# A change to a kernel

A Trainium2 kernel in raw Bass. Each change is traced through the code before it is run; then its result is given, and at the end why.

## The inputs

From the reference program:

~~~python
D_MODEL = 1024
BATCH = 1
SEQ = 512
DEPTH = 4
CHUNK = 64
N_MIXERS = 3
EPS = 1e-6
N_FOX = (DEPTH + 2) // 3
N_S5 = (DEPTH + 1) // 3
N_POOL = DEPTH // 3
FOX_HEADS = 16
FOX_HEAD_DIM = D_MODEL // FOX_HEADS
Q_BLOCK = 128
FOX_IN = 3 * D_MODEL + FOX_HEADS
FORGET_BIAS_CENTER = 3.0
S5_GROUP = 16
S5_GROUPS = D_MODEL // S5_GROUP
S5_STATE = 64
S5_DT_MIN = 1e-3
S5_DT_MAX = 1e-1
POOL_WINDOWS = (2, 4, 8, 16)
POOL_GROUPS = len(POOL_WINDOWS)
POOL_WIDTH = D_MODEL // POOL_GROUPS
D_FF = -(-8 * D_MODEL // (3 * 256)) * 256
F32 = jnp.float32
DEPTH_2 = 2
MLA_HEADS = 8
QK_NOPE_DIM = 64
QK_ROPE_DIM = 32
V_HEAD_DIM = 64
Q_LORA_RANK = 256
KV_LORA_RANK = 128
QK_HEAD_DIM = QK_NOPE_DIM + QK_ROPE_DIM
D_ATTN = MLA_HEADS * V_HEAD_DIM
ROPE_THETA = 10000.0
SSD_HEADS = 8
SSD_HEAD_DIM = 64
SSD_GROUPS = 2
SSD_STATE = 128
CONV_WIDTH = 4
CHUNK_2 = 128
D_SSD = SSD_HEADS * SSD_HEAD_DIM
D_CONV = D_SSD + 2 * SSD_GROUPS * SSD_STATE
D_MIX = D_ATTN + D_SSD
N_MOD = 6
def setup_inputs(seed=0):
    out = dict(first_inputs(seed))
    for name, value in second_inputs(seed + 1).items():
        if name != "x":
            out[name + "_2"] = value
    return out
def setup_inputs(seed=0):
    import zlib
    import numpy as np
    out = dict(_drawn_inputs(seed))
    spreads = {}
    factors = {'s5_a_re': 8.0,
     'pool_b': 8.0,
     'norm2_w_2': 2.722,
     'b_ada_2': 3.353,
     'q_a_norm_w_2': 8.0,
     'kv_a_norm_w_2': 8.0,
     'q_nope_norm_w_2': 8.0,
     'q_pe_norm_w_2': 8.0,
     'k_nope_norm_w_2': 8.0,
     'k_pe_norm_w_2': 8.0,
     'conv_b_2': 8.0,
     'd_skip_2': 3.04,
     'ssd_norm_w_2': 3.938}
    for name, (base, spread) in spreads.items():
        noise = np.random.default_rng([zlib.crc32(name.encode()), seed]).standard_normal(out[name].shape)
        drawn = base * np.exp(spread * noise) if base else spread * noise
        out[name] = __import__('jax').numpy.asarray(drawn.astype(out[name].dtype))
    for name, factor in factors.items():
        out[name] = (out[name] * factor).astype(out[name].dtype)
    return out
~~~

## The kernel

This version passes the check below. Parts that the changes do not touch are left out, as marked.

~~~python
from contextlib import ExitStack, contextmanager
import numpy as np
# ... lines 3 to 8 stand in the diff
ACT = mybir.ActivationFunctionType
AX = mybir.AxisListType
P = 128
S = 512
ST = S // P
D = 1024
DK = D // P
FF = 2816
FK = FF // P
# ... lines 18 to 21 left out
MH = 8
NOPE, ROPE = 64, 32
QH = NOPE + ROPE
Q_LORA, KV_LORA = 256, 128
D_ZI = Q_LORA + KV_LORA + ROPE
D_XBC = D_ZI + 512
# ... lines 28 to 34 stand in the diff
class Count:
    def __init__(self, sem):
        self.sem = sem
        self.done = 0
# ... lines 39 to 44 stand in the diff
    b_turned c_turned bu_ready y_ready c_active mod_taken angles second_loaded sines conv_ready acs_ready
    cb_ready acsT_ready xdtd_ready bt_ready2 st_ready am_ready decay_ready xdt_ready l_ready sc_ready
    cth_ready y_gated ysq_ready cb_done bt_done last_spread dec_arg bc_ready bm_ready ysq_used e_ready yh_done
    a_ready rows_turned cd_ready xt_done st_done ystd_ready lsq_ready raw_taken lat_ready lv_taken stat_ready
    normed isq_ready rot_taken lsq_used raw_ready isq_used kpe_copied lv_done rot_done lstd_ready stat_std
    cos_done stat_spread ct_ready filled sq_ready sq_used std_ready h_scaled pair_taken half_ready out_taken
    x_loaded params_loaded turn_taken stored
""".split()
def due(n):
    return not isinstance(n, int) or n > 0
class Chain:
    def __init__(self, sem):
        self.sem, self.base, self.k = sem, 0, 0
    def __call__(self, eng, ins):
        self.k += 1
        ins.then_inc(self.sem, 1)
        eng.wait_ge(self.sem, self.base + self.k)
# ... lines 62 to 68 left out
        self.base, self.k = b + n * per, 0
def columns():
    at, n = {}, 0
    for name, rows in (("mix", 32), ("ffn", 32), ("final", 8), ("s5_d", 8), ("pool_b", 8), ("pool_s", 8)):
        at[name] = n
# ... lines 74 to 76 left out
        at[name] = n
        n += rows
    for name, rows in (("q_a", 4), ("kv_a", 2), ("conv_b", 16), ("ssd_n", 8), ("conv_w", 64), ("c", 8)):
        at[name] = n
# ... lines 81 to 83 left out
def shape_constants():
# ... lines 85 to 89 left out
    last = np.zeros((P, P))
    last[P - 1] = 1
    future = np.where(np.arange(P)[None, :] > np.arange(P)[:, None], BIG, 0)
    half = (np.arange(P)[:, None] // N5 == (np.arange(P)[None, :] % 32) // C5).astype(float)
# ... lines 94 to 100 left out
    parts = dict(gather=gather, ident=ident, rot=rot, last=last, future=future, past=future.T, half=half, rc=rc, inv=invc)
    at, n = {}, 0
    for k, v in parts.items():
        at[k] = (n, n + v.shape[1])
        n += v.shape[1]
    return at, np.concatenate(list(parts.values()), axis=1).astype(np.float32)
# ... lines 107 to 110 left out
    SPREAD[2 * _n + 1, _n, NOPE:] = 1
SPREAD = SPREAD.reshape(32, -1)
class Machine:
    def __init__(self, nc, ctx, d):
# ... lines 115 to 125 stand in the diff
        self.rstd = sb("rstd", [P, S])
        self.consts = sb("consts", [P, CONSTS.shape[1]])
        self.cols = sb("cols", [P, 384])
        self.mean_w = sb("mean_w", [P, P])
        self.ones = sb("ones", [P, P])
        self.identb = sb("identb", [P, P], BF16)
        self.futureb = sb("futureb", [P, P], BF16)
        self.pastb = sb("pastb", [P, P], BF16)
        self.eps = sb("eps", [P, 1])
        self.wdt = sb("wdt", [P, 2, DK, MH])
# ... lines 136 to 147 left out
        self.mod = sb("mod", [P, 2, 48])
        self.tok_v = self.act[:, 0:8, :].rearrange("p a s -> p (a s)").rearrange("p (t d) -> p t d", t=ST)
        self.tok_out = self.act[:, 8:16, :].rearrange("p a s -> p (a s)").rearrange("p (t d) -> p t d", t=ST)
        self.ps = ctx.enter_context(nc.psum_tensor("ps", [P, 8, S], F32))
        self.w_in = [ctx.enter_context(nc.semaphore(f"w_in{i}")) for i in range(2)]
        self.chunk_done = ctx.enter_context(nc.semaphore("chunk_done"))
        self.counts = {name: Count(ctx.enter_context(nc.semaphore(name))) for name in SEMAPHORES}
        self.sem = {name: c.sem for name, c in self.counts.items()}
# ... lines 156 to 161 left out
    def col(self, name, k):
        return self.cols[:, COL[name] + k:COL[name] + k + 1]
    def count(self, name):
        return self.counts[name]
    def at(self, name, n):
        return n + self.counts[name].done
    def loads(self, todo):
        def run(sp):
            for load, c0, j0, j1 in todo:
                if j1 - j0 >= 6:
                    n2 = (j1 - j0) // 2
# ... lines 173 to 179 left out
    def load_one(self, sp, load, c0, j, slot, wait):
        aps = load(j, self.w[slot])
        if wait:
            sp.wait_ge(self.chunk_done, j + (c0 - 1))
        for dst, src in aps:
            sp.dma_start(dst, src).then_inc(self.w_in[slot], 32 // len(aps))
def finish(m, **totals):
    for name, n in totals.items():
        m.count(name).done += n
class Stage:
    n = 0
    load = None
    def __init__(self, m):
        self.m = m
    def sync(self, e): pass
    def tensor(self, e): pass
    def vector(self, e): pass
    def scalar(self, e): pass
    def gpsimd(self, e): pass
    def end(self): pass
    def landed(self, pe, j, parity):
        if isinstance(j, int):
            pe.wait_ge(self.m.w_in[parity], 32 * ((self.c0 + j) // 2 + 1))
# ... lines 203 to 212 stand in the diff
                for u in range(2):
                    body((i, first + u))
        else:
            with chain.loop(eng, n2, per) as i:
                for u in range(2):
                    body((i, first + u))
        first += 2 * n2
    for j in range(first, n):
        body(j)
def val(j):
    return j if isinstance(j, int) else j[0] * 2 + j[1]
def par(j):
    return (j if isinstance(j, int) else j[1]) % 2
class Norm:
    def __init__(self, m, gain, shift=None):
        self.m, self.gain, self.shift = m, gain, shift
    def scalar(self, e):
        m, nc = self.m, self.m.nc
        sq_ready, sq_used, std_ready = m.count("sq_ready"), m.count("sq_used"), m.count("std_ready")
        for k in range(DK):
            if k >= 2:
                e.wait_ge(sq_used.sem, sq_used.at(k - 1))
            nc.scalar.activation(m.sq[:, k % 2, :], m.x[:, k, :], ACT.Square).then_inc(sq_ready.sem, 1)
        e.wait_ge(sq_used.sem, sq_used.at(DK))
        nc.scalar.activation(m.std[:], m.ps[:, 7, :], ACT.Sqrt, bias=m.eps[:, 0:1]).then_inc(std_ready.sem, 1)
        if self.shift:
            pre, h_ready = m.count("h_scaled"), m.count("h_ready")
            for k in range(DK):
                e.wait_ge(pre.sem, pre.at(k + 1))
                nc.scalar.activation(m.h[:, k, :], m.h[:, k, :], ACT.Identity, bias=self.shift(k)).then_inc(h_ready.sem, 1)
    def tensor(self, e):
        m, nc = self.m, self.m.nc
        sq_ready, sq_used = m.count("sq_ready"), m.count("sq_used")
        for k in range(DK):
            e.wait_ge(sq_ready.sem, sq_ready.at(k + 1))
            nc.tensor.matmul(m.ps[:, 7, :], m.mean_w[:], m.sq[:, k % 2, :], start=k == 0, stop=k == DK - 1).then_inc(sq_used.sem, 1)
    def vector(self, e):
        m, nc = self.m, self.m.nc
        std_ready = m.count("std_ready")
        out = m.count("h_scaled" if self.shift else "h_ready")
        e.wait_ge(std_ready.sem, std_ready.at(1))
        m.dve(e, nc.vector.reciprocal(m.rstd[:], m.std[:]))
        for k in range(DK):
            nc.vector.scalar_tensor_tensor(self.dst(k), m.x[:, k, :], self.gain(k), m.rstd[:], ALU.mult, ALU.mult).then_inc(out.sem, 1)
    def dst(self, k):
        return self.m.h[:, k, :]
    def end(self):
        finish(self.m, sq_ready=DK, sq_used=DK, std_ready=1, h_ready=DK)
        if self.shift:
            finish(self.m, h_scaled=DK)
class GateUp(Stage):
    def __init__(self, m, w, width, norm, glu=False):
        super().__init__(m)
        self.wt, self.width, self.norm, self.glu = w, width, norm, glu
        self.n = width // 256
        self.rhs = m.h
        self.src = w.rearrange("(k p) n -> p k n", p=P)
    def load(self, j, slot):
        v = slot[:, 0:DK * 512].rearrange("p (k g n) -> p k g n", k=DK, g=2)
        return [(v[:, :, g, :], self.src[:, :, bass.ds(j * 256 + g * self.width, 256)]) for g in range(2)]
    def tensor(self, e):
        m, nc = self.m, self.m.nc
        h_ready, taken = m.count("h_ready"), m.count("pair_taken")
        if self.norm:
            self.norm.tensor(e)
        def chunk(j):
            slot = (self.c0 + par(j)) % 2
            self.landed(e, j, slot)
            if not (isinstance(j, int) and j < 2):
                e.wait_ge(taken.sem, val(j) + (taken.done - 1))
            v = m.w[slot][:, 0:DK * 512].rearrange("p (k b n) -> p k b n", k=DK, b=4)
            for k in range(DK):
                if self.norm and isinstance(j, int) and j == 0:
                    e.wait_ge(h_ready.sem, h_ready.at(k + 1))
                for b in range(4):
                    last = nc.tensor.matmul(m.ps[:, par(j) * 4 + b, :], v[:, k, b, :], m.h[:, k, :], start=k == 0, stop=k == DK - 1)
            last.then_inc(m.chunk_done, 1)
        pairs(e, self.n, 1, chunk)
    def scalar(self, e):
        m, nc = self.m, self.m.nc
        taken, half = m.count("pair_taken"), m.count("half_ready")
        if self.norm:
            self.norm.scalar(e)
        def chunk(j):
            if not (isinstance(j, int) and j < 2):
                e.wait_ge(taken.sem, val(j) + (taken.done - 1))
            e.wait_ge(m.chunk_done, val(j) + (self.c0 + 1))
            b = par(j) * 4 + 2 * self.glu
            nc.scalar.activation(m.sg[:, par(j)], m.ps[:, b:b + 2, :], ACT.Sigmoid if self.glu else ACT.Silu).then_inc(half.sem, 1)
        pairs(e, self.n, 1, chunk)
    def vector(self, e):
        m, nc = self.m, self.m.nc
        taken, half = m.count("pair_taken"), m.count("half_ready")
        if self.norm:
            self.norm.vector(e)
        def chunk(j):
            e.wait_ge(half.sem, val(j) + (half.done + 1))
            b = par(j) * 4 + 2 * (not self.glu)
            if self.glu:
                m.dve(e, nc.vector.tensor_tensor(m.sg[:, par(j)], m.sg[:, par(j)], m.ps[:, b:b + 2, :], ALU.mult))
                xs = m.x[:, bass.ds(val(j) * 2, 2), :]
                nc.vector.tensor_tensor(xs, xs, m.sg[:, par(j)], ALU.add).then_inc(taken.sem, 1)
            else:
                nc.vector.tensor_tensor(m.act[:, bass.ds(val(j) * 2, 2), :], m.sg[:, par(j)], m.ps[:, b:b + 2, :], ALU.mult).then_inc(taken.sem, 1)
        pairs(e, self.n, self.n if self.glu else 1, chunk)
    def end(self):
        if self.norm:
            self.norm.end()
        finish(self.m, pair_taken=self.n, half_ready=self.n)
class Project(Stage):
    def __init__(self, m, w, src, gate=None, turn=None, tok=None):
        super().__init__(m)
        self.tok = tok if tok is not None else m.tok_out
        self.srcs, self.gate, self.turn = src, gate, turn
        self.kt = w.shape[0] // P
        self.n = D // 256
        self.wv = w.rearrange("(k p) n -> p k n", p=P)
    def load(self, j, slot):
        v = slot[:, 0:self.kt * 256].rearrange("p (k n) -> p k n", k=self.kt)
        return [(v, self.wv[:, :, bass.ds(j * 256, 256)])]
    def tensor(self, e):
        m, nc = self.m, self.m.nc
        taken = m.count("out_taken")
        if self.turn:
            for k in range(self.turn):
                if due(k - 3):
                    e.wait_ge(m.sem["h_ready"], m.at("h_ready", k - 3))
# ... lines 340 to 342 left out
        def chunk(j):
# ... lines 344 to 350 left out
                    e.wait_ge(m.sem["h_ready"], m.at("h_ready", k + 1))
# ... lines 352 to 355 left out
    def vector(self, e):
# ... lines 357 to 360 left out
            nc.vector.tensor_copy(m.h[:, k, :], m.ps[:, 4 + k % 4, :]).then_inc(m.sem["h_ready"], 1)
        def chunk(j):
            e.wait_ge(m.chunk_done, val(j) + (self.c0 + 1))
            for b in range(2):
                xs = m.x[:, 2 * j + b, :]
                gate = self.gate(2 * j + b) if self.gate else 1.0
# ... lines 367 to 370 left out
    def end(self):
        finish(self.m, out_taken=self.n, h_ready=self.turn or 0, turned=self.turn or 0)
class Softplus:
    def __init__(self, m, y, a, b, out):
        self.m, self.y, self.a, self.b, self.out = m, y, a, b, out
    def scalar(self, e):
        m, nc = self.m, self.m.nc
        e.wait_ge(m.sem["sp_y"], m.at("sp_y", 1))
        m.acts(e, nc.scalar.activation(self.a, self.y, ACT.Abs))
        nc.scalar.activation(self.a, self.a, ACT.Exp, scale=-1.0).then_inc(m.sem["sp_e"], 1)
        e.wait_ge(m.sem["sp_u"], m.at("sp_u", 1))
        nc.scalar.activation(self.out, self.b, ACT.Ln).then_inc(m.sem["sp_ln"], 1)
# ... lines 383 to 394 left out
    def end(self):
        finish(self.m, sp_y=1, sp_e=1, sp_u=1, sp_ln=1)
class FoxV(Stage):
    n = 2
    def __init__(self, m, l, norm):
        super().__init__(m)
        self.l, self.norm = l, norm
        self.wv = m.d["fox_w_in"][l].rearrange("(k p) n -> p k n", p=P)
        f = m.act
        self.sp = Softplus(m, f[0:FH, 16, :], f[0:FH, 17, :], f[0:FH, 18, :], f[0:FH, 19, :])
    def load(self, j, slot):
        return [(slot[:, 0:DK * 512].rearrange("p (k n) -> p k n", k=DK), self.wv[:, :, bass.ds(2 * D + j * 512, 512)])]
# ... lines 407 to 417 left out
                    e.wait_ge(m.sem["h_ready"], m.at("h_ready", k + 1))
# ... lines 419 to 446 left out
    def end(self):
        self.norm.end()
        self.sp.end()
        finish(self.m, v_taken=2, c_ready=1, turned=1, ct_ready=1)
class Attention(Stage):
# ... lines 452 to 497 left out
        last = nc.scalar.activation(self.pb[j % 2][:, 0:n], self.logit_src(j)[:, 0:n], ACT.Exp, bias=self.nm[:, j % 4:j % 4 + 1],
                                    scale=self.scale, accum_out=self.rs[:, j % 4:j % 4 + 1])
# ... lines 500 to 511 left out
    def run(self, e, chain, per, now, later, prologue):
        prologue()
        def unit(p):
            first = isinstance(p, int) and p == 0
# ... lines 516 to 521 left out
        n2 = (self.units - 2) // 2
# ... lines 523 to 538 left out
        finish(self.m, logits_taken=n, logits_ready=n, exp_ready=n, pt_ready=n, p_turned=n, o_taken=n, pv_done=n, max_ready=n)
class FoxAttention(Attention):
    n = units = FH // 2
    per = 2 * ST
    scale = 1.0
    taken = "logits_taken"
    def __init__(self, m, l):
# ... lines 546 to 555 left out
    def load(self, j, slot):
        v = slot[:, 0:DK * 256].rearrange("p (k g n) -> p k g n", k=DK, g=2)
        return [(v[:, :, g, :], self.wv[:, :, bass.ds(j * P + g * D, P)]) for g in range(2)]
# ... lines 559 to 570 left out
    def nxt(self, p):
# ... lines 572 to 574 left out
        slot = (self.c0 + par(p)) % 2
# ... lines 576 to 613 left out
    def scalar(self, e):
        def now(p, j):
            self.exp(e, p, j)
            if j == 6 and not (isinstance(p, int) and p == self.units - 1):
                self.stage_act(e, self.nxt(p))
        self.run(e, None, 0, now, [(1, self.copy_turned)], lambda: self.stage_act(e, 0))
# ... lines 620 to 652 left out
    def end(self):
        self.finish_steps()
        finish(self.m, q_staged=self.n, k_staged=self.n, cm_ready=self.n, ck_done=self.n)
class Linear(Stage):
    def __init__(self, m, w, norm, dst):
        super().__init__(m)
        self.norm, self.dst = norm, dst
        self.n = w.shape[1] // 512
        self.wv = w.rearrange("(k p) n -> p k n", p=P)
    def load(self, j, slot):
        return [(slot[:, 0:DK * 512].rearrange("p (k n) -> p k n", k=DK), self.wv[:, :, bass.ds(j * 512, 512)])]
# ... lines 664 to 674 left out
                    e.wait_ge(m.sem["h_ready"], m.at("h_ready", k + 1))
# ... lines 676 to 678 left out
    def scalar(self, e):
        m, nc = self.m, self.m.nc
        self.norm.scalar(e)
        for j in range(self.n):
            e.wait_ge(m.chunk_done, self.c0 + j + 1)
            nc.scalar.activation(self.dst(j), m.ps[:, 4 * (j % 2):4 * (j % 2) + 4, :], ACT.Copy).then_inc(m.sem["quad_taken"], 1)
    def vector(self, e):
        self.norm.vector(e)
    def end(self):
        self.norm.end()
        finish(self.m, quad_taken=self.n)
class PoolMix(Stage):
    n = 1
    def __init__(self, m, norm):
        super().__init__(m)
        self.norm = norm
    def load(self, j, slot):
        return [(slot[:, 0:2048].rearrange("p (k n) -> p k n", k=8), self.m.d["pool_w"].rearrange("l g (k p) n -> p (l g k) n", p=P))]
# ... lines 697 to 725 left out
        e.wait_ge(m.sem["h_ready"], m.at("h_ready", DK))
# ... lines 727 to 747 left out
    def end(self):
        self.norm.end()
        finish(self.m, pads_clear=1, diff_ready=4, pooled=DK - 1, biased=DK)
class Gelu:
    def __init__(self, m):
        self.m = m
    def scalar(self, e):
        m, nc = self.m, self.m.nc
        for k in range(DK):
            nc.scalar.activation(m.h[:, k, :], m.h[:, k, :], ACT.Gelu_apprx_tanh).then_inc(m.sem["h_ready"], 1)
    def tensor(self, e): pass
    def vector(self, e): pass
    def end(self):
        finish(self.m, h_ready=DK)
def s5_buffers(m):
    v = {}
    at = 0
# ... lines 765 to 771 left out
class S5Prepare(Stage):
# ... lines 773 to 784 left out
    def tensor(self, e):
# ... lines 786 to 788 left out
        src = (b["a0"][0:32, 0:128], b["a0"][0:32, 128:256], b["a1"][0:32, 0:128])
# ... lines 790 to 844 left out
        three = lambda a, n: a.rearrange("p (i a) -> p i a", a=n)
# ... lines 846 to 868 left out
    def end(self):
        finish(self.m, s5_loaded=16 * 7, s5_rows=1, turned=1, s5_step=2, s5_act=2)
class S5Scan(Stage):
# ... lines 872 to 935 left out
        tmp = m.sg[:, 0, :, :]
# ... lines 937 to 957 left out
    def vector(self, e):
# ... lines 959 to 962 left out
        half = m.c("half").rearrange("p (r g c) -> p r g c", r=4, g=2)
# ... lines 964 to 966 left out
        def prep_b(q):
# ... lines 968 to 972 left out
            for i, k in enumerate(("btr", "bti")):
                src = m.ps[:, 6, i * P:(i + 1) * P].rearrange("p (a n) -> p a n", a=1).broadcast_to([P, 4, P])
                last = tt(b[k].rearrange("p (r n) -> p r n", r=4), rowm, src, ALU.mult)
            last.then_inc(m.sem["bt_ready"], 1)
        def prep_c(q):
            for i, k in enumerate(("cr", "ci")):
                src = b[k].rearrange("p (q a n) -> p q a n", q=8, a=1)[:, bass.ds(q, 1), :, :].rearrange("p q a n -> p (q a) n").broadcast_to([P, 2, N5])
# ... lines 980 to 983 left out
            stt(ct[1], m.ps[:, 7, P:2 * P], -1.0, m.c("half"), ALU.mult, ALU.mult).then_inc(m.sem["ct_ready5"], 1)
# ... lines 985 to 1026 left out
    def end(self):
        n = 4 * DK
        finish(self.m, bin_ready=DK, cin_ready=DK, b_turned=DK, c_turned=DK, bt_ready=DK, ct_ready5=DK, bu_ready=n, bu_taken=n,
               x_ready=n, y_ready=n, y_taken=DK)
class Ada(Stage):
    n = 6 * D // 512
    def __init__(self, m, l):
        super().__init__(m)
        self.l = l
        self.wv = m.d["w_ada_2"][l].rearrange("(k p) n -> p k n", p=P)
    def load(self, j, slot):
        return [(slot[:, 0:DK * 512].rearrange("p (k n) -> p k n", k=DK), self.wv[:, :, bass.ds(j * 512, 512)])]
    def sync(self, e):
# ... lines 1040 to 1043 left out
        with m.nc.allow_non_contiguous_dma(reason="short parameter vectors"):
# ... lines 1045 to 1052 left out
            for h in range(2):
                src = d["d_skip_2"].rearrange("l (t h) -> h (l t)", h=2)[h:h + 1, :].broadcast_to([64, 8])
                e.dma_start(m.dskip[64 * h:64 * h + 64, :], src).then_inc(ld.sem, 16)
            e.dma_start(m.misc.bitcast(I32)[0:QH, 0:S], d["positions_2"].broadcast_to([QH, S])).then_inc(ld.sem, 16)
    def tensor(self, e):
        m, nc = self.m, self.m.nc
        e.wait_ge(m.sem["c_active"], m.at("c_active", 1))
        def chunk(j):
# ... lines 1061 to 1077 left out
    def vector(self, e):
# ... lines 1079 to 1099 left out
        def chunk(j):
            e.wait_ge(m.chunk_done, val(j) + (self.c0 + 1))
            tt(m.mod[:, self.l, bass.ds(val(j) * 4, 4)], m.ps[:, par(j), 0:4], m.cols[:, bass.ds(val(j) * 4 + b0, 4)], ALU.add).then_inc(m.sem["mod_taken"], 1)
# ... lines 1103 to 1108 left out
    def end(self):
        finish(self.m, c_active=1, mod_taken=self.n)
        if self.l == 0:
            finish(self.m, second_loaded=16 * 17, angles=1, sines=2)
class SecondIn(Stage):
    n = 4
    def __init__(self, m, l, norm):
        super().__init__(m)
        self.l, self.norm = l, norm
# ... lines 1118 to 1123 left out
    def load(self, j, slot):
        a, n = self.span[j]
        return [(slot[:, 0:DK * n].rearrange("p (k n) -> p k n", k=DK), self.wv[:, :, a:a + n])]
# ... lines 1127 to 1143 left out
                    e.wait_ge(m.sem["h_ready"], m.at("h_ready", k + 1))
# ... lines 1145 to 1185 left out
    def end(self):
        self.norm.end()
        self.sp.end()
        finish(self.m, quad_taken=4, conv_ready=8, pads_clear=1)
class Ssd(Stage):
    def __init__(self, m, l):
# ... lines 1192 to 1203 left out
        self.xs = lambda t: ac[:, 13 + t, :]
# ... lines 1205 to 1214 left out
        ps = m.ps
# ... lines 1216 to 1230 left out
        for i, src in enumerate((self.dt, self.acs)):
# ... lines 1232 to 1236 left out
        mm(ps[:, 1, 0:32], m.c("last"), self.acsT, start=True, stop=True).then_inc(m.sem["last_spread"], 1)
# ... lines 1238 to 1325 left out
    def vector(self, e):
# ... lines 1327 to 1342 left out
        three = lambda a: a.rearrange("p (h n) -> p h n", h=MH)
# ... lines 1344 to 1365 left out
        def gate(t):
            e.wait_ge(m.sem["yh_done"], m.at("yh_done", 2 * t + 2))
            y = m.h[:, 4 + t, :]
            do(stt(y, self.xs(t), m.dskip[:, 4 * self.l + t:4 * self.l + t + 1], m.ps[:, 4 + t % 2, :], ALU.mult, ALU.add))
            tt(y, y, m.act[:, t, :], ALU.mult).then_inc(m.sem["y_gated"], 1)
# ... lines 1371 to 1386 left out
    def end(self):
        finish(self.m, cb_done=2, bt_done=2, xt_done=ST, acs_ready=1, cb_ready=2, rows_turned=1, acsT_ready=1, last_spread=1,
               xdtd_ready=ST - 1, bt_ready2=2, st_ready=ST - 1, st_done=ST - 1, am_ready=MH, decay_ready=1, xdt_ready=ST, l_ready=MH,
               bc_ready=MH, bm_ready=MH, sc_ready=MH, cth_ready=MH, y_gated=4, yh_done=MH, ysq_ready=4, ysq_used=4,
               a_ready=1, cd_ready=1, dec_arg=1, e_ready=MH, ystd_ready=2)
class LatentUp(Stage):
    n = 1
    ITEMS = 2 * MH
    def __init__(self, m, l):
# ... lines 1396 to 1402 left out
        self.tmp = [mi[0:QH, 8 * S:9 * S], mi[0:QH, 9 * S:10 * S]]
        self.stat = mi[0:32, 10 * S:11 * S]
        self.item = lambda n: m.act[0:QH, 4 + n, :]
    def load(self, j, slot):
        d = self.m.d
        return [(slot[:, 0:1536].rearrange("p (k n) -> p k n", k=2), d["w_q_up_2"][self.l].rearrange("(k p) n -> p k n", p=P)),
                (slot[:, 1536:2560], d["w_kv_up_2"][self.l])]
    def tensor(self, e):
        m, nc = self.m, self.m.nc
        mm, ps = nc.tensor.matmul, m.ps
# ... lines 1413 to 1415 left out
        slot = self.c0 % 2
# ... lines 1417 to 1455 left out
    def stats(self, e, n):
        m = self.m
        e.wait_ge(m.sem["isq_ready"], m.at("isq_ready", n + 1))
        m.nc.tensor.matmul(m.ps[0:32, 6, :], m.gather[0:QH, 30 - 2 * n:62 - 2 * n], m.sg[0:QH, n % 2, 0, :], start=n == 0, stop=n == self.ITEMS - 1).then_inc(m.sem["isq_used"], 1)
# ... lines 1460 to 1465 left out
    def scalar(self, e):
        m, nc = self.m, self.m.nc
        act = nc.scalar.activation
        for i in range(3):
            act(m.sg[:, i // 2, i % 2, :], self.qa[i], ACT.Square).then_inc(m.sem["lsq_ready"], 1)
        for i, (n, w) in enumerate(((2, Q_LORA), (3, KV_LORA))):
            e.wait_ge(m.sem["lsq_used"], m.at("lsq_used", n))
            act(self.rs[i][:], m.ps[:, i, :], ACT.Sqrt, bias=m.eps[:, 0:1], scale=1 / w).then_inc(m.sem["lstd_ready"], 1)
        for n in range(self.ITEMS):
            rows = QH if n < MH else NOPE
            e.wait_ge(m.sem["raw_ready"], m.at("raw_ready", n + 1))
            if n < MH:
                act(self.item(n), m.ps[0:rows, 2 + n % 4, :], ACT.Copy).then_inc(m.sem["raw_taken"], 1)
            else:
                act(self.item(n)[0:NOPE], m.ps[0:rows, 2 + n % 4, :], ACT.Copy).then_inc(m.sem["raw_taken"], 1)
# ... lines 1481 to 1485 left out
            act(m.sg[0:QH, n % 2, 0, :], self.item(n), ACT.Square).then_inc(m.sem["isq_ready"], 1)
        for t in range(ST):
            if t < ST - 1:
                e.wait_ge(m.sem["lv_done"], m.at("lv_done", t + 1))
            else:
                e.wait_ge(m.chunk_done, self.c0 + 1)
            act(self.tok_v[:, t, :], m.ps[:, t % 2, :], ACT.Copy).then_inc(m.sem["lv_taken"], 1)
        e.wait_ge(m.sem["isq_used"], m.at("isq_used", self.ITEMS))
        act(self.stat, m.ps[0:32, 6, :], ACT.Sqrt, bias=m.eps[0:32, 0:1]).then_inc(m.sem["stat_std"], 1)
# ... lines 1495 to 1501 left out
    def vector(self, e):
        m, nc = self.m, self.m.nc
        tt, ts, stt = nc.vector.tensor_tensor, nc.vector.tensor_scalar, nc.vector.scalar_tensor_tensor
        for i, (tiles, name) in enumerate((((0, 1), "q_a"), ((2,), "kv_a"))):
            e.wait_ge(m.sem["lstd_ready"], m.at("lstd_ready", i + 1))
            m.dve(e, nc.vector.reciprocal(self.rs[i][:], self.rs[i][:]))
            for t in tiles:
                col = m.col(name, 2 * self.l + t) if i == 0 else m.col(name, self.l)
                stt(self.qa[t], self.qa[t], col, self.rs[i][:], ALU.mult, ALU.mult).then_inc(m.sem["lat_ready"], 1)
        e.wait_ge(m.sem["stat_std"], m.at("stat_std", 1))
        nc.vector.reciprocal(self.stat, self.stat).then_inc(m.sem["stat_ready"], 1)
        def rotated(n):
            e.wait_ge(m.sem["rot_done"], m.at("rot_done", n + 1))
            tt(self.tmp[n % 2], m.rope[0:QH, 1, :], m.ps[0:QH, 4 + n % 2, :], ALU.mult).then_inc(m.sem["rot_taken"], 1)
# ... lines 1516 to 1525 left out
    def end(self):
        n = self.ITEMS
        finish(self.m, lsq_ready=3, lsq_used=3, raw_taken=n, raw_ready=n, lat_ready=3, lv_taken=ST, lv_done=ST - 1, stat_ready=1, normed=n,
               stat_spread=n, isq_ready=n, isq_used=n, rot_taken=n, rot_done=n, lstd_ready=2, kpe_copied=MH, stat_std=1, cos_done=n)
class LatentAttention(Attention):
    units = MH
    per = ST
    scale = 1.0
    n = 0
    def __init__(self, m, up):
        super().__init__(m)
        self.up = up
        self.setup_views()
        self.qs = [m.misc[0:QH, i * S:(i + 1) * S] for i in (8, 9)]
        self.tok = m.misc[:, 14 * S:18 * S].rearrange("p (t n) -> p t n", t=ST)
# ... lines 1541 to 1548 left out
    def tensor(self, e):
        m = self.m
        def now(p, j):
            if j == 0:
                e.wait_ge(m.sem["q_staged"], m.at("q_staged", val(p) + 1))
# ... lines 1554 to 1557 left out
    def stage(self, e, p):
        m, nc = self.m, self.m.nc
        src = m.act[0:QH, bass.ds(val(p) + 4, 1), :].rearrange("p a s -> p (a s)")
        nc.scalar.activation(self.qs[par(p)], src, ACT.Copy, scale=QH ** -0.5).then_inc(m.sem["q_staged"], 1)
    def scalar(self, e):
        def now(p, j):
            self.exp(e, p, j)
            if j == 2 and not (isinstance(p, int) and p == self.units - 1):
                self.stage(e, p + 1 if isinstance(p, int) else (p[0], p[1] + 1))
        self.run(e, None, 0, now, [(1, self.copy_turned)], lambda: self.stage(e, 0))
    def vector(self, e):
        m, nc = self.m, self.m.nc
        def now(p, j):
            s, n = self.s(p, j), (j + 1) * P
            e.wait_ge(m.sem["logits_ready"], m.at("logits_ready", s + 1))
            nc.vector.tensor_reduce(self.nm[:, j % 4:j % 4 + 1], m.ps[:, 4 + j % 2, 0:n], AX.X, ALU.max, negate=True).then_inc(m.sem["max_ready"], 1)
        self.run(e, m.dve, self.per, now, [(2, self.output)], lambda: None)
# ... lines 1575 to 1580 stand in the diff
        self.loaded = m.count("x_loaded")
        self.par = m.count("params_loaded")
        e.dma_start(m.consts[:], d["consts"]).then_inc(self.par.sem, 16)
        e.dma_start(m.spread[:], d["spread"]).then_inc(self.par.sem, 16)
        e.dma_start(m.act[:, 0:8, :].rearrange("p a s -> p (a s)").rearrange("p (t d) -> p t d", t=ST),
# ... lines 1586 to 1588 left out
        def put(a, name, src):
            r = COL[name] % 128 if a < 2 else COL[name] - 256
            n = src.shape[0]
            e.dma_start(rows[r:r + n, a, :], src).then_inc(self.par.sem, 16)
# ... lines 1593 to 1607 left out
        for l in range(2):
            e.dma_start(m.wf[:, l], d["fox_w_in"][l, :, 3 * D:3 * D + FH].rearrange("(k p) n -> p k n", p=P)).then_inc(self.par.sem, 16)
        with m.nc.allow_non_contiguous_dma(reason="sixteen biases of heads"):
            for l in range(2):
                e.dma_start(m.small[0:FH, l:l + 1], d["fox_b_f"][l].rearrange("(h a) -> h a", a=1)).then_inc(self.par.sem, 16)
# ... lines 1613 to 1619 left out
    def tensor(self, e):
# ... lines 1621 to 1623 left out
        e.wait_ge(self.par.sem, 16 * 21)
# ... lines 1625 to 1635 left out
    def vector(self, e):
        m, nc = self.m, self.m.nc
        moved, taken = m.count("turned"), m.count("turn_taken")
        e.wait_ge(self.par.sem, 16 * 21)
# ... lines 1640 to 1648 left out
    def end(self):
        finish(self.m, turned=DK + 1, turn_taken=DK + 1, x_loaded=16, params_loaded=16 * 21, filled=5)
# ... lines 1651 to 1662 left out
    def vector(self, e):
        m, nc = self.m, self.m.nc
        moved, taken = m.count("turned"), m.count("turn_taken")
        for n in range(8):
            e.wait_ge(moved.sem, moved.at(n + 1))
            nc.vector.tensor_copy(m.act[:, n, :], m.ps[:, n % 4, :]).then_inc(taken.sem, 1)
# ... lines 1669 to 1676 left out
class FinalNorm(Stage):
    def __init__(self, m, norm):
        super().__init__(m)
        self.norm = norm
        norm.dst = lambda k: m.x[:, k, :]
    def tensor(self, e): self.norm.tensor(e)
    def scalar(self, e): self.norm.scalar(e)
    def vector(self, e): self.norm.vector(e)
    def end(self): self.norm.end()
def build(nc, d):
    with ExitStack() as ctx:
        m = Machine(nc, ctx, d)
        stages = [Setup(m)]
        stages += plan(m, d)
        stages.append(Store(m))
        n = 0
        for s in stages:
            s.c0 = n
            n += s.n
        issued = 0
        for s in stages:
            want = min(n, s.c0 + s.n + 2)
            todo = []
            for t in stages:
                a, b = max(issued, t.c0), min(want, t.c0 + t.n)
                if b > a:
                    todo.append((t.load, t.c0, a - t.c0, b - t.c0))
# ... lines 1704 to 1706 left out
            with nc.Block() as block:
# ... lines 1708 to 1717 left out
                @block.scalar
                def _(act):
                    s.scalar(act)
                @block.vector
# ... lines 1722 to 1727 stand in the diff
        mix = Norm(m, lambda k, l=l: m.col("mix", 8 * l + k))
        if l % 3 == 0:
            out.append(FoxV(m, l // 3, mix))
            out.append(FoxAttention(m, l // 3))
            out.append(Project(m, d["fox_w_out"][l // 3], lambda k: m.h[:, k, :], turn=DK))
        elif l == 1:
            four = lambda j: m.act[:, 4 * j:4 * j + 4, :]
            out.append(Linear(m, d["s5_w_in"][0], mix, four))
            out.append(S5Prepare(m))
            out.append(S5Scan(m))
# ... lines 1738 to 1745 stand in the diff
        gain = lambda i, k, l=l: m.gains[:, l, i, k:k + 1]
        out.append(Ada(m, l))
        out.append(SecondIn(m, l, Norm(m, lambda k, g=gain: g(0, k), lambda k, mod=mod: mod(0, k))))
        out.append(Ssd(m, l))
        up = LatentUp(m, l)
        out.append(up)
# ... lines 1752 to 1759 stand in the diff
         "pool_scale", "ffn_w_gate_up", "ffn_w_down", "c_2", "positions_2", "norm1_w_2", "norm2_w_2", "w_ada_2",
         "b_ada_2", "w_in_2", "q_a_norm_w_2", "w_q_up_2", "kv_a_norm_w_2", "w_kv_up_2", "q_nope_norm_w_2",
         "q_pe_norm_w_2", "k_nope_norm_w_2", "k_pe_norm_w_2", "conv_w_2", "conv_b_2", "dt_bias_2", "a_log_2",
         "d_skip_2", "ssd_norm_w_2", "w_out_2", "w_gate_up_2", "w_down_2"]
# ... lines 1764 to 1780 left out
~~~

## The check

Each version is built for the chip and then run in the instruction-level simulator with its race detector on. The run must end, and the outputs must be finite and agree with the reference within bounds. A version can fail by a data race, a semaphore race, a deadlock, NaN or inf, wrong values, a read of memory that it has not written, or a refusal by the build. The simulator fills memory that was never written with NaN and refuses most reads of bytes that still belong to an earlier tile. The race detector takes semaphore waits and drains, with what follows from them, as order. Queue order serves between TensorE's matmuls and transposes, except in the row-tile case below; on another engine it does not order a compute instruction's write after an earlier compute instruction's read, whatever the distance. It also counts as data races, when nothing orders them, two engines on one PSUM bank and 32-partition quadrant, reads included; two matmuls from different row tiles of one tiling mode into one bank and quadrant; and two Pool instructions in which different Q7 cores both read or both write the same 16 partitions, the cores being counted from each operand's start partition. A wait on an engine's compute instruction covers its earlier compute instructions. Most reads of SBUF or PSUM bytes last written under another tensor's name are refused, padding included.

## Change 1, to the kernel above

~~~diff
--- before.py
+++ after.py
@@ -3,6 +3,7 @@
 import concourse.bass as bass
 from concourse import mybir
 F32 = mybir.dt.float32
+F32R = mybir.dt.float32r
 BF16 = mybir.dt.bfloat16
 I32 = mybir.dt.int32
 ALU = mybir.AluOpType
@@ -28,7 +29,9 @@
 D_DT = D_XBC + 1024
 CONVW = 4
 BIG = -1e30
-SLOT = FK * 256
+SLOT = DK * 512
+FH_K = FK // 2
+HALF_SLOT = DK * 256
 TWO_PI = 2 * np.pi
 TURN_PARTS = (6.28125, 0.0019340515136718750, float(TWO_PI - 6.28125 - 0.0019340515136718750))
 PI_IN = float(np.nextafter(np.float32(np.pi), np.float32(0)))
@@ -39,6 +42,7 @@
     def at(self, n):
         return n + self.done
 SEMAPHORES = """
+    w_hi_ready prod_done hi_ready
     h_ready turned sp_y sp_u sp_e sp_ln c_ready v_taken exp_ready pt_ready o_taken max_ready p_turned pv_done
     cm_ready q_staged k_staged ck_done logits_ready logits_taken quad_taken diff_ready pooled pads_clear
     biased s5_rows s5_step s5_loaded s5_act bin_ready cin_ready bt_ready bu_taken x_ready ct_ready5 y_taken
@@ -115,11 +119,23 @@
         self.nc, self.d, self.ctx = nc, d, ctx
         def sb(name, shape, dt=F32):
             return ctx.enter_context(nc.sbuf_tensor(name, shape, dt))
+        base = nc.sbuf_base
+        base = ((base() if callable(base) else base) + 31) // 32 * 32
+        sb("arena", [P, (2 * DK + FK) * S + 4 * HALF_SLOT])
+        def at(name, floats, shape, dt=F32):
+            return nc.alloc_sbuf_tensor_at(name, shape, dt, offset=base + 4 * floats)
+        self.h = at("hT", 0, [P, DK, S])
+        self.act = at("act", DK * S, [P, FK, S])
+        self.misc = at("misc", (DK + FK) * S, [P, 18 * S])
+        self.h_hi = at("h_hi", 0, [P, DK, S], F32R)
+        self.h_lo = at("h_lo", DK * S, [P, DK, S], F32R)
+        self.a_hi = at("a_hi", 2 * DK * S, [P, FH_K, S], F32R)
+        self.a_lo = at("a_lo", (2 * DK + FH_K) * S, [P, FH_K, S], F32R)
+        w0 = (2 * DK + FK) * S
+        self.w_hi = [at(f"w_hi{i}", w0 + i * HALF_SLOT, [P, HALF_SLOT], F32R) for i in range(2)]
+        self.w_lo = [at(f"w_lo{i}", w0 + (2 + i) * HALF_SLOT, [P, HALF_SLOT], F32R) for i in range(2)]
         self.x = sb("xT", [P, DK, S])
-        self.h = sb("hT", [P, DK, S])
-        self.act = sb("act", [P, FK, S])
         self.w = [sb(f"w{i}", [P, SLOT]) for i in range(2)]
-        self.misc = sb("misc", [P, 18 * S])
         self.sg = sb("sg", [P, 2, 2, S])
         self.sq = sb("sq", [P, 2, S])
         self.std = sb("std", [P, S])
@@ -203,10 +219,10 @@
         else:
             i, u = j
             pe.wait_ge(self.m.w_in[parity], i * 32 + 32 * ((self.c0 + u) // 2 + 1))
-def pairs(eng, n, first, body, chain=None, per=0):
+def pairs(eng, n, first, body, chain=None, per=0, tail=0):
     for j in range(min(first, n)):
         body(j)
-    n2 = (n - first) // 2
+    n2 = (n - first - tail) // 2
     if n2 >= 2:
         if chain is None:
             with eng.Fori(0, n2) as i:
@@ -1575,6 +1591,181 @@
     def end(self):
         self.finish_steps()
         finish(self.m, q_staged=self.units)
+class SplitNorm:
+    def __init__(self, m, gain, shift=None):
+        self.m, self.gain, self.shift = m, gain, shift
+        self.plain = Norm(m, gain)
+    def tmp(self, k):
+        return self.m.sg[:, k // 2 % 2, k % 2, :]
+    def tensor(self, e):
+        self.plain.tensor(e)
+    def scalar(self, e):
+        m, nc = self.m, self.m.nc
+        for k in range(DK):
+            if k >= 2:
+                e.wait_ge(m.sem["sq_used"], m.at("sq_used", k - 1))
+            nc.scalar.activation(m.sq[:, k % 2, :], m.x[:, k, :], ACT.Square).then_inc(m.sem["sq_ready"], 1)
+        e.wait_ge(m.sem["sq_used"], m.at("sq_used", DK))
+        nc.scalar.activation(m.std[:], m.ps[:, 7, :], ACT.Sqrt, bias=m.eps[:, 0:1]).then_inc(m.sem["std_ready"], 1)
+        for k in range(DK):
+            e.wait_ge(m.sem["h_scaled"], m.at("h_scaled", k + 1))
+            shift = self.shift(k) if self.shift else 0.0
+            nc.scalar.activation(m.h_hi[:, k, :], self.tmp(k), ACT.Identity if self.shift else ACT.Copy, bias=shift).then_inc(m.sem["hi_ready"], 1)
+    def vector(self, e):
+        m, nc = self.m, self.m.nc
+        e.wait_ge(m.sem["std_ready"], m.at("std_ready", 1))
+        m.dve(e, nc.vector.reciprocal(m.rstd[:], m.std[:]))
+        def rest(k):
+            e.wait_ge(m.sem["hi_ready"], m.at("hi_ready", k + 1))
+            nc.vector.scalar_tensor_tensor(m.h_lo[:, k, :], self.tmp(k), self.shift(k) if self.shift else 0.0,
+                                           m.h_hi[:, k, :].bitcast(F32), ALU.add, ALU.subtract).then_inc(m.sem["h_ready"], 1)
+        for k in range(DK):
+            if k >= 4:
+                e.wait_ge(m.sem["h_ready"], m.at("h_ready", k - 3))
+            nc.vector.scalar_tensor_tensor(self.tmp(k), m.x[:, k, :], self.gain(k), m.rstd[:], ALU.mult, ALU.mult).then_inc(m.sem["h_scaled"], 1)
+            if k >= 1:
+                rest(k - 1)
+        rest(DK - 1)
+    def end(self):
+        finish(self.m, sq_ready=DK, sq_used=DK, std_ready=1, h_ready=DK, h_scaled=DK, hi_ready=DK)
+class Split(Stage):
+    before = after = None
+    def off(self):
+        return 1 if self.before else 0
+    def split_count(self, name, j):
+        return val(j) + (self.m.counts[name].done + 1 - self.off())
+    def split_hi(self, e, j, slot, free):
+        m, nc = self.m, self.m.nc
+        free()
+        self.landed(e, j, slot)
+        nc.scalar.activation(m.w_hi[slot][:, 0:self.size], m.w[slot][:, 0:self.size], ACT.Copy).then_inc(m.sem["w_hi_ready"], 1)
+    def split_lo(self, e, slot, count):
+        m, nc = self.m, self.m.nc
+        e.wait_ge(m.sem["w_hi_ready"], count)
+        nc.vector.tensor_tensor(m.w_lo[slot][:, 0:self.size], m.w[slot][:, 0:self.size], m.w_hi[slot][:, 0:self.size].bitcast(F32), ALU.subtract).then_inc(m.chunk_done, 1)
+    def ahead(self, e, j, engine):
+        m = self.m
+        slot = (self.c0 + par(j) + 1) % 2
+        own = not isinstance(j, int) or j + 1 < self.n
+        stage = self if own else self.after
+        if stage is None:
+            return
+        def free():
+            if due(val(j)):
+                e.wait_ge(m.sem["prod_done"], m.at("prod_done", val(j)))
+        nxt = (j + 1 if isinstance(j, int) else (j[0], j[1] + 1)) if own else 0
+        if engine == "scalar":
+            stage.split_hi(e, nxt, slot, free)
+        else:
+            free()
+            count = self.split_count("w_hi_ready", j) + 1
+            stage.split_lo(e, slot, count)
+    def first(self, e, engine):
+        if not self.before:
+            slot = self.c0 % 2
+            if engine == "scalar":
+                self.split_hi(e, 0, slot, lambda: None)
+            else:
+                self.split_lo(e, slot, self.split_count("w_hi_ready", 0))
+    def three(self, out, slot, at, a, k, kt):
+        m, nc = self.m, self.m.nc
+        hi, lo = m.w_hi[slot][:, at:at + P], m.w_lo[slot][:, at:at + P]
+        nc.tensor.matmul(out, hi, a[0][:, k, :], start=k == 0, stop=False)
+        nc.tensor.matmul(out, hi, a[1][:, k, :], start=False, stop=False)
+        return nc.tensor.matmul(out, lo, a[0][:, k, :], start=False, stop=k == kt - 1)
+    def end(self):
+        finish(self.m, prod_done=self.n, w_hi_ready=self.n - self.off() + (1 if self.after else 0))
+class SplitGateUp(Split):
+    def __init__(self, m, w, half, norm):
+        super().__init__(m)
+        self.norm, self.n, self.size = norm, FH_K, DK * 256
+        self.src = w.rearrange("(k p) n -> p k n", p=P)
+        self.off0 = half * FH_K * P
+    def load(self, j, slot):
+        v = slot[:, 0:self.size].rearrange("p (k g n) -> p k g n", k=DK, g=2)
+        return [(v[:, :, g, :], self.src[:, :, bass.ds(j * P + (g * FF + self.off0), P)]) for g in range(2)]
+    def tensor(self, e):
+        m = self.m
+        if self.norm:
+            self.norm.tensor(e)
+        def chunk(j):
+            slot = (self.c0 + par(j)) % 2
+            e.wait_ge(m.chunk_done, val(j) + (self.c0 + 1))
+            if due(val(j) - 1):
+                e.wait_ge(m.sem["pair_taken"], m.at("pair_taken", val(j) - 1))
+            for k in range(DK):
+                if self.norm and isinstance(j, int) and j == 0:
+                    e.wait_ge(m.sem["h_ready"], m.at("h_ready", k + 1))
+                for b in range(2):
+                    last = self.three(m.ps[:, par(j) * 2 + b, :], slot, k * 256 + b * P, (m.h_hi, m.h_lo), k, DK)
+            last.then_inc(m.sem["prod_done"], 1)
+        pairs(e, self.n, 1, chunk)
+    def scalar(self, e):
+        m, nc = self.m, self.m.nc
+        self.first(e, "scalar")
+        if self.norm:
+            self.norm.scalar(e)
+        def chunk(j):
+            self.ahead(e, j, "scalar")
+            if due(val(j) - 1):
+                e.wait_ge(m.sem["pair_taken"], m.at("pair_taken", val(j) - 1))
+            e.wait_ge(m.sem["prod_done"], m.at("prod_done", val(j) + 1))
+            nc.scalar.activation(m.sg[:, par(j), 0, :], m.ps[:, par(j) * 2, :], ACT.Silu).then_inc(m.sem["half_ready"], 1)
+        pairs(e, self.n, 2, chunk, tail=1)
+    def vector(self, e):
+        m, nc = self.m, self.m.nc
+        self.first(e, "vector")
+        if self.norm:
+            self.norm.vector(e)
+            e.wait_ge(m.sem["h_ready"], m.at("h_ready", DK))
+        def chunk(j):
+            self.ahead(e, j, "vector")
+            e.wait_ge(m.sem["half_ready"], m.at("half_ready", val(j) + 1))
+            t = m.sg[:, par(j), 1, :]
+            m.dve(e, nc.vector.tensor_tensor(t, m.sg[:, par(j), 0, :], m.ps[:, par(j) * 2 + 1, :], ALU.mult))
+            hi = m.a_hi[:, bass.ds(val(j), 1), :].rearrange("p a s -> p (a s)")
+            lo = m.a_lo[:, bass.ds(val(j), 1), :].rearrange("p a s -> p (a s)")
+            m.dve(e, nc.vector.tensor_scalar(hi, t, 1.0, None, ALU.mult))
+            nc.vector.tensor_tensor(lo, t, hi.bitcast(F32), ALU.subtract).then_inc(m.sem["pair_taken"], 1)
+        pairs(e, self.n, 2, chunk, m.dve, 4, tail=1)
+    def end(self):
+        super().end()
+        if self.norm:
+            self.norm.end()
+        finish(self.m, pair_taken=self.n, half_ready=self.n)
+class SplitDown(Split):
+    def __init__(self, m, w, half, gate=None):
+        super().__init__(m)
+        self.gate, self.n, self.size = gate, DK, FH_K * P
+        self.src = w[half * FH_K * P:(half + 1) * FH_K * P, :].rearrange("(k p) n -> p k n", p=P)
+    def load(self, j, slot):
+        return [(slot[:, 0:self.size].rearrange("p (k n) -> p k n", k=FH_K), self.src[:, :, bass.ds(j * P, P)])]
+    def tensor(self, e):
+        m = self.m
+        def chunk(j):
+            slot = (self.c0 + par(j)) % 2
+            e.wait_ge(m.chunk_done, val(j) + (self.c0 + 1))
+            if due(val(j) - 1):
+                e.wait_ge(m.sem["out_taken"], m.at("out_taken", val(j) - 1))
+            for k in range(FH_K):
+                last = self.three(m.ps[:, par(j), :], slot, k * P, (m.a_hi, m.a_lo), k, FH_K)
+            last.then_inc(m.sem["prod_done"], 1)
+        pairs(e, self.n, 2, chunk, tail=1)
+    def scalar(self, e):
+        self.first(e, "scalar")
+        pairs(e, self.n, 2, lambda j: self.ahead(e, j, "scalar"), tail=1)
+    def vector(self, e):
+        m, nc = self.m, self.m.nc
+        self.first(e, "vector")
+        def chunk(j):
+            self.ahead(e, j, "vector")
+            e.wait_ge(m.sem["prod_done"], m.at("prod_done", val(j) + 1))
+            xs = m.x[:, bass.ds(val(j), 1), :].rearrange("p a s -> p (a s)")
+            nc.vector.scalar_tensor_tensor(xs, m.ps[:, par(j), :], self.gate(val(j)) if self.gate else 1.0, xs, ALU.mult, ALU.add).then_inc(m.sem["out_taken"], 1)
+        pairs(e, self.n, 2, chunk, tail=1)
+    def end(self):
+        super().end()
+        finish(self.m, out_taken=self.n)
 class Setup(Stage):
     def sync(self, e):
         m, d = self.m, self.m.d
@@ -1722,6 +1913,13 @@
                 def _(dve):
                     s.vector(dve)
             s.end()
+def swiglu(m, out, gate_up, down, norm, gate=None):
+    parts = []
+    for half in range(2):
+        parts += [SplitGateUp(m, gate_up, half, None if half else norm), SplitDown(m, down, half, gate)]
+    for a, b in zip(parts, parts[1:]):
+        a.after, b.before = b, a
+    out += parts
 def plan(m, d):
     out = []
     for l in range(4):
@@ -1738,8 +1936,7 @@
             out.append(GateUp(m, d["s5_w_glu"][0], D, Gelu(m), glu=True))
         else:
             out.append(PoolMix(m, mix))
-        out.append(GateUp(m, d["ffn_w_gate_up"][l], FF, Norm(m, lambda k, l=l: m.col("ffn", 8 * l + k))))
-        out.append(Project(m, d["ffn_w_down"][l], lambda k: m.act[:, k, :]))
+        swiglu(m, out, d["ffn_w_gate_up"][l], d["ffn_w_down"][l], SplitNorm(m, lambda k, l=l: m.col("ffn", 8 * l + k)))
     out.append(FinalNorm(m, Norm(m, lambda k: m.col("final", k))))
     for l in range(2):
         mod = lambda i, k, l=l: m.mod[:, l, 8 * i + k:8 * i + k + 1]
@@ -1752,8 +1949,8 @@
         att = LatentAttention(m, up)
         out.append(att)
         out.append(Project(m, d["w_out_2"][l], lambda k: m.h[:, k, :], turn=4, gate=lambda k, mod=mod: mod(2, k), tok=att.tok))
-        out.append(GateUp(m, d["w_gate_up_2"][l], FF, Norm(m, lambda k, g=gain: g(1, k), lambda k, mod=mod: mod(3, k))))
-        out.append(Project(m, d["w_down_2"][l], lambda k: m.act[:, k, :], gate=lambda k, mod=mod: mod(5, k)))
+        swiglu(m, out, d["w_gate_up_2"][l], d["w_down_2"][l], SplitNorm(m, lambda k, g=gain: g(1, k), lambda k, mod=mod: mod(3, k)),
+               lambda k, l=l: m.mod[:, l, bass.ds(k + 40, 1)])
     return out
 NAMES = ["x", "mix_norm_g", "ffn_norm_g", "final_norm_g", "fox_w_in", "fox_b_f", "fox_w_out", "s5_w_in", "s5_a_re",
          "s5_a_im", "s5_log_dt", "s5_b_re", "s5_b_im", "s5_c_re", "s5_c_im", "s5_d", "s5_w_glu", "pool_w", "pool_b",
~~~

### Trace

1. Hunks in order.
- `F32R` is added. `SLOT` goes from 5632 to 4096 floats; `FH_K` = 11 and `HALF_SLOT` = 2048 are new.
- Semaphores `w_hi_ready prod_done hi_ready` are added.
- An arena is allocated, with `hT`, `act` and `misc` placed in it beside the aliases `h_hi h_lo a_hi a_lo w_hi w_lo`.
- `pairs` gains `tail`.
- `SplitNorm`, `Split`, `SplitGateUp` and `SplitDown` are new. They use `sg`, PSUM banks 0-3 and 7, and `chunk_done`, `prod_done`, `pair_taken`, `half_ready`, `out_taken`.
- `swiglu` replaces each FFN's `GateUp` and `Project` in both halves of `plan`.

2. Space. Old `h`+`act`+`misc` is 16384+45056+36864 = 98304 bytes, and two old slots take 45056: 143360. The new arena is 38·512+8192 = 27648 floats = 110592 bytes, and two slots take 32768: 143360. No growth beyond alignment.

3. Alias map, in units of 512 floats: `h_hi` 0-8 (`hT`), `h_lo` 8-16, `a_hi` 16-27, `a_lo` 27-38, `w_hi` 38-46, `w_lo` 46-54; `act` 8-30, `misc` 30-48. The split tiles do not overlap one another. Does the smaller slot still hold every other load? GateUp, FoxV, Linear and Ada use 8·512 = 4096; Project with kt = 8 uses 2048; LatentUp 2560. The kt = 22 Project is gone. SecondIn's spans are left out; the printed column bounds 416, 928 and 1952 suggest pieces of at most 512.

4. Foreign-name reads. PE reads `h_hi`/`h_lo` for all 8 k, and `SplitNorm` writes all 8. `w_hi[0:size]` and `w_lo[0:size]` are written at the size PE indexes: 7·256+256 = 2048, and 11·128 = 1408. `a_hi`/`a_lo` 0-10 are written by 11 chunks. Later stages under `hT` start with `Norm` writing all eight k. Is anything kept in `misc` across an FFN? The base FFN never touched `misc`; the new one overwrites it. Printed uses (positions, `tmp`, `stat`, `qs`, `tok`) lie inside one mixer. The definition of `m.rope`, which would live across both layers, is left out, so this stays a residual.

5. `pairs` by hand. n=11, first 2, tail 1: 0, 1, then n2=4 covering 2-9, then 10. n=8: 0, 1, n2=2 covering 2-5, then 6, 7. PE in gate-up with first 1 runs 0, then 1-10. So the last chunk is always a Python int, and `own` is decided correctly: tuple chunks always have a successor.

6. Split counts. With D = `w_hi_ready.done` at gate-up 0, `first` waits D+1 and `ahead(j)` waits D+j+2. At j=10 that is D+12, the down stage's chunk 0. `end` adds 11+1=12. In down, off=1, so `ahead(0)` waits D'+1, and `end` adds 8-1+1=8. Gate-up 1 adds 11-1+1=11 and the last down 7. Total: 38 splits for 38 chunks. Counts agree.

7. Weight slots. Could scalar overwrite `w_hi` while PE reads it? `ahead(j)` writes chunk j+1 into the slot of j-1 after `prod_done` ≥ at(j), so products 0..j-1 are complete. The vector read of the old `w_hi` precedes that product, because PE waited on `chunk_done`, incremented by `split_lo`. At j=0 the slot belongs to the earlier block. The next stage's chunk 0 takes slot (c0+11)%2, its own c0%2. This closes for `w_lo` too, since vector calls the same `free()`.

8. DMA into `m.w`. `load_one` waits `chunk_done` ≥ c0+j-1, so chunk j-2 has been split. `split_lo` follows `w_hi_ready`, hence both readers finished. In a loop, `nxt` (i, u+1) gives `i*32 + 32*((c0+u+1)//2+1)`, one 32 per parity per trip. Two APs add 16 each, one AP adds 32. Only vector increments `chunk_done` in split stages, so each wait has one meaning.

9. `SplitNorm`. `tmp(k)` has four positions. Does k=4 overwrite `tmp(0)` early? Vector waits `h_ready` ≥ 1, incremented by `rest(0)`, which waited for scalar's `hi_ready` ≥ 1; both reads are over. `rest(k)` reads vector's own `tmp(k)` only after scalar waited for `h_scaled`, a completed write. The Trainium skill's VectorE page warns that the pipeline drain does not make such a read safe; here the semaphore path does. No cycle: `rest(0)` is issued at k=1.

10. From norm to chunks. Vector waits `h_ready` ≥ DK before its first `sg[:,0,1,:]` write; scalar's `sg[:,0,0,:]` write follows `prod_done` ≥ 1, which followed all `h_ready`.
In chunk j, vector overwrites t last read by its own chunk j-2. Is that same-engine write ordered? `half_ready` ≥ j+1 came from scalar after `pair_taken` ≥ j-1, so chunk j-2's final subtract is complete. The chain has two `m.dve` calls per chunk and two chunks per trip: 4, the `per` given.

11. PSUM. Gate-up chunk j uses banks 2·par and 2·par+1. PE waits `pair_taken` ≥ j-1 before reuse, and that increment follows scalar's read via `half_ready`. Trip j=1 waits for 0, trip 2 for 1, trip 10 for 9. Bank 7 is separate. Down uses bank par with `out_taken` ≥ j-1. Each bank holds one accumulation group, `start` only on its first product. As the Trainium skill's PSUM page states, such a first matmul clears its whole bank × quadrants; no other group is open there.

12. Progress. Scalar `ahead(j)` needs product j-1 and the load of j+1, which needs splits through j-1. Vector needs scalar's split; PE chunk j needs split j, issued in `ahead(j-1)`. Dependencies run backwards, with no cycle.

13. Values. Half 0 adds into `x`, but half 1 uses retained `h_hi`/`h_lo`, so the norm stays that of the original `x`. Column offsets `j*P + g*FF + half*1408` and rows `half*1408` match. hi·hi + hi·lo + lo·hi omits only lo·lo.

14. Operands. All F32R matmul operands are written as F32R by ACT or DVE; subtractions view hi as F32. The shift enters hi through ACT bias and lo through the stt scalar. `Copy` takes the immediate 0.0. The newest form is the gate `m.mod[:, l, bass.ds(k + 40, 1)]`, a [P,1] scalar with a register offset inside a loop. The printed lines show register offsets only on tensor operands; the Trainium skill does not say whether a pointer scalar may carry one.

15. Forecast. No certain fault was found. Residuals are the register-offset scalar, overlapping placement at build, and unseen data kept in `misc`. The riskiest new access is the overwrite of the split weight tiles, closed by `e.wait_ge(m.sem["prod_done"], m.at("prod_done", val(j)))`. A pass is expected.

Verdict before the run: it passes the check (chance of passing: 72 in 100).

### Result

The version passed the check.

## Why change 1 passed

A near version deadlocked:

~~~text
DeadlockException: Deadlock detected!
simulate(): machine quiescent with 7 timeline(s) still parked — deadlock:
  The program has branches, so an instruction said to be still to come may never run.
  Core 0: ACT is stuck at I-1561 (Activation, kernel.py:1641): w_in0 (Sem100) is 608 and must be >= 640. Everything found on this core that adds to it has run; SP I-1358 (DMACopy, kernel.py:201) is the last in program order.
[cut]
~~~

From that version to this one:

~~~diff
--- before.py
+++ after.py
@@ -220,8 +220,8 @@
             i, u = j
             pe.wait_ge(self.m.w_in[parity], i * 32 + 32 * ((self.c0 + u) // 2 + 1))
-def pairs(eng, n, first, body, chain=None, per=0):
+def pairs(eng, n, first, body, chain=None, per=0, tail=0):
     for j in range(min(first, n)):
         body(j)
-    n2 = (n - first) // 2
+    n2 = (n - first - tail) // 2
     if n2 >= 2:
         if chain is None:
@@ -1712,5 +1712,5 @@
             e.wait_ge(m.sem["prod_done"], m.at("prod_done", val(j) + 1))
             nc.scalar.activation(m.sg[:, par(j), 0, :], m.ps[:, par(j) * 2, :], ACT.Silu).then_inc(m.sem["half_ready"], 1)
-        pairs(e, self.n, 2, chunk)
+        pairs(e, self.n, 2, chunk, tail=1)
     def vector(self, e):
         m, nc = self.m, self.m.nc
@@ -1728,5 +1728,5 @@
             m.dve(e, nc.vector.tensor_scalar(hi, t, 1.0, None, ALU.mult))
             nc.vector.tensor_tensor(lo, t, hi.bitcast(F32), ALU.subtract).then_inc(m.sem["pair_taken"], 1)
-        pairs(e, self.n, 2, chunk, m.dve, 4)
+        pairs(e, self.n, 2, chunk, m.dve, 4, tail=1)
     def end(self):
         super().end()
@@ -1751,8 +1751,8 @@
                 last = self.three(m.ps[:, par(j), :], slot, k * P, (m.a_hi, m.a_lo), k, FH_K)
             last.then_inc(m.sem["prod_done"], 1)
-        pairs(e, self.n, 2, chunk)
+        pairs(e, self.n, 2, chunk, tail=1)
     def scalar(self, e):
         self.first(e, "scalar")
-        pairs(e, self.n, 2, lambda j: self.ahead(e, j, "scalar") if not (isinstance(j, int) and j == self.n - 1) else self.ahead(e, j, "scalar"))
+        pairs(e, self.n, 2, lambda j: self.ahead(e, j, "scalar"), tail=1)
     def vector(self, e):
         m, nc = self.m, self.m.nc
@@ -1763,5 +1763,5 @@
             xs = m.x[:, bass.ds(val(j), 1), :].rearrange("p a s -> p (a s)")
             nc.vector.scalar_tensor_tensor(xs, m.ps[:, par(j), :], self.gate(val(j)) if self.gate else 1.0, xs, ALU.mult, ALU.add).then_inc(m.sem["out_taken"], 1)
-        pairs(e, self.n, 2, chunk)
+        pairs(e, self.n, 2, chunk, tail=1)
     def end(self):
         super().end()
@@ -1879,5 +1879,5 @@
         m = Machine(nc, ctx, d)
         stages = [Setup(m)]
-        stages += [s for i, s in enumerate(plan(m, d)) if i in [3, 4, 5, 6]]
+        stages += plan(m, d)
         stages.append(Store(m))
         n = 0
~~~

`ahead` picks what to split next with `own = not isinstance(j, int) or j + 1 < self.n`, so a looped chunk always counts as having a successor in its own stage. The last chunk must therefore be unrolled. In `SplitDown` (n=8, first=2), `n2 = (n - first - tail) // 2` with `tail=1` gives 2 trips, chunks 2-5. Chunks 6 and 7 are then plain ints, so at 7 the stage becomes `self.after`, or `ahead` returns when that is `None`.

Without the tail there are 3 trips, and chunk 7 is a tuple. The near version kept only one FFN: 11+8+11+8 = 38 chunks, 0 to 37. At the last down's chunk 7, scalar calls `split_hi` for a chunk 38 that no load supplies. The even chunks 0 to 36 give `w_in0` 19·32 = 608, while `landed` asks for 32·(38//2+1) = 640. Those are the message's two numbers. The named ACT instruction is likely the `w_hi` copy.

In half 0 the same slip would split with the down stage's `size`, 1408, where the next gate-up chunk needs 2048. No message shows the effect of that. The rule comes from the code and the message.

The trace in hindsight. Step 5 decided it: `tail=1` leaves the last chunk on scalar and vector as an int, so `own` is right. Step 6's count of 38 splits agrees. Step 5 is false where it says "So the last chunk is always a Python int" and "tuple chunks always have a successor": PE in gate-up passes no tail, n2 = 10//2 = 5, and chunk 10 is the tuple (4, 2). It does no harm, since PE does not call `ahead`.

Steps 3, 4 and 14 rested on left-out lines or open doubts: SecondIn's spans, what lives in `misc`, and the register-offset gate. The pass settles these for the build and simulator, along with placement in the arena; nothing about the chip follows.

To carry over. When a pipelined body works one chunk ahead and picks its successor by whether the index is a Python int, run the loop split for every chunk count and confirm that each engine calling that look-ahead gets its last chunk unrolled.
